# A change to a kernel

A Trainium2 kernel in raw Bass. Each change is traced through the code before it is run; then its result is given, and at the end why.

## The inputs

From the reference program:

~~~python
D_MODEL = 1024
BATCH = 1
SEQ = 512
DEPTH = 1
CHUNK = 64
EPS = 1e-6
NEG_INF = -1e30
ATT_HEADS = 8
ATT_HEAD_DIM = 64
ATT_WIDTH = ATT_HEADS * ATT_HEAD_DIM
LEFT_CHUNKS = 8
BAND_CHUNKS = LEFT_CHUNKS + 1
BAND = BAND_CHUNKS * CHUNK
REL_MAX = 128
REL_BUCKETS = (CHUNK - 1) + REL_MAX + 1
SSM_WIDTH = D_MODEL - ATT_WIDTH
SSM_GROUP = 16
SSM_GROUPS = SSM_WIDTH // SSM_GROUP
SSM_STATE = 64
MIX_WIDTH = ATT_WIDTH + SSM_WIDTH
IN_WIDTH = 3 * ATT_WIDTH + SSM_WIDTH
MEM_LEN = 256
MEM_HEADS = 4
MEM_HEAD_DIM = D_MODEL // MEM_HEADS
PEER_HEADS = 8
PEER_KEYS = 128
PEER_EXPERTS = PEER_KEYS * PEER_KEYS
PEER_TOPK = 16
PEER_QDIM = 256
PEER_BLOCK = 128
DEPTH_2 = 2
SSD_HEAD_DIM = 64
SSD_INNER = D_MODEL
SSD_HEADS = SSD_INNER // SSD_HEAD_DIM
SSD_GROUPS = 2
SSD_STATE = 128
SSD_CONV = 4
SSD_CHUNK = 128
SSD_XBC = SSD_INNER + 2 * SSD_GROUPS * SSD_STATE
MLA_HEADS = D_MODEL // 128
MLA_NOPE = 128
MLA_ROPE = 64
MLA_V = 128
MLA_Q_LORA = D_MODEL // 2
MLA_QBLOCK = 128
def setup_inputs(seed=0):
    out = dict(first_inputs(seed))
    for name, value in second_inputs(seed + 1).items():
        if name != "x":
            out[name + "_2"] = value
    return out
def setup_inputs(seed=0):
    import zlib
    import numpy as np
    out = dict(_drawn_inputs(seed))
    spreads = {}
    factors = {'att_q_g': 2.762,
     'ssm_lam_re': 33.251,
     'ssm_b_glu': 6.856,
     'norm_mem_g': 8.0,
     'norm_memkv_g': 7.022,
     'mem_q_g': 8.0,
     'mem_k_g': 8.0,
     'norm1_g_2': 3.117,
     'ssd_conv_b_2': 8.0,
     'ssd_d_2': 64.0,
     'ssd_norm_g_2': 23.997,
     'mla_q_norm_g_2': 8.0,
     'mla_kv_norm_g_2': 8.0,
     'gdn_norm_g_2': 8.0,
     'norm2_g_2': 2.867,
     'final_norm_g_2': 7.945}
    for name, (base, spread) in spreads.items():
        noise = np.random.default_rng([zlib.crc32(name.encode()), seed]).standard_normal(out[name].shape)
        drawn = base * np.exp(spread * noise) if base else spread * noise
        out[name] = jnp.asarray(drawn.astype(out[name].dtype))
    for name, factor in factors.items():
        out[name] = (out[name] * factor).astype(out[name].dtype)
    return out
~~~

## The kernel

This version passes the check below. Parts that the changes do not touch are left out, as marked.

~~~python
import math
from contextlib import ExitStack, contextmanager
import concourse.bass as bass
from concourse import mybir
F32 = mybir.dt.float32
F32R = mybir.dt.float32r
I32 = mybir.dt.int32
U32 = mybir.dt.uint32
ALU = mybir.AluOpType
ACT = mybir.ActivationFunctionType
AX = mybir.AxisListType
P = 128
T = 512
TT = T // P
D = 1024
DC = D // P
EPS = 1e-6
NEG = -1e30
SLOTS = 4
# ... lines 20 to 25 left out
ROOMS = (160, 160 + ROOM)
class Rooms:
    def __init__(self):
        self.turn, self.left = 0, None
    def enter(self, n):
        assert n <= ROOM
        first = ROOMS[self.turn % 2]
        self.turn += 1
        before, self.left = self.left, range(first, first + n)
        return self.left, before
ROOMS_NOW = [Rooms()]
@contextmanager
def stage(nc, names):
    names = names.split()
    numbers, before = ROOMS_NOW[0].enter(len(names))
# ... lines 41 to 49 left out
class Chain:
    def __init__(self, eng, sem):
        self.eng, self.sem, self.n = eng, sem, 0
# ... lines 53 to 69 left out
class Norm:
    NAMES = "squared_act squared_dve summed rooted inverse spread scaled high low"
    def __init__(self, nc, x, y, chunks, group, tools, width, gain, scratch, banks, pair=None, mean=True, parts=1):
        self.nc, self.x, self.chunks, self.group, self.width, self.gain = nc, x, chunks, group, width, gain
        self.scratch, self.banks, self.pair, self.mean, self.parts = scratch, banks, pair, mean, parts
        buffer, self.eps, self.ident, columns, _ = tools
        self.columns = columns[:, 0:1] if parts == 1 else columns[:, 1:3]
        self.y = scratch if pair else y
        self.groups = chunks // group
        self.tiles = x(0).shape[-1] // P
        n = self.groups * self.tiles * parts
        self.sums, self.root = banks[4][:, 0:n], buffer[:, 0:n]
# ... lines 82 to 91 left out
        nc.scalar.activation(self.root, self.sums, ACT.Sqrt, scale=1.0 / self.width if self.mean else 1.0, bias=self.eps)\
# ... lines 93 to 141 left out
    def beside(self, at, pace=1, source=None):
        self.at, self.pace, self.source = at, pace, source
        return self
    def step(self, i):
# ... lines 146 to 194 left out
class GroupNorm:
    NAMES = "squared added spread rooted inverse scaled high low"
    def __init__(self, nc, x, y, chunks, group, tools, width, gain, scratch, banks, at, pace=1, source=None, pair=None, ones=None):
        self.nc, self.x, self.y, self.chunks, self.group, self.width, self.gain = nc, x, y, chunks, group, width, gain
        self.scratch, self.banks, self.at, self.pace, self.source, self.pair = scratch, banks, at, pace, source, pair
        self.eps, self.ones = tools[1], tools[4] if ones is None else ones
        self.n = x(0).shape[-1]
    def take(self, sems):
        (self.squared, self.added, self.spread, self.rooted, self.inverse, self.scaled, self.high, self.low) = sems
# ... lines 204 to 248 left out
    def pool(self, pool):
        for c in range(self.chunks if self.pair else 0):
            pool.wait_ge(self.high, c + 1)
            self.nc.gpsimd.tensor_tensor(self.pair[1](c), self.y(c), self.pair[0](c).bitcast(F32), ALU.subtract).then_inc(self.low, 1)
class Split:
    NAMES = "high low"
    def __init__(self, nc, x, chunks, pair):
        self.nc, self.x, self.chunks, self.pair = nc, x, chunks, pair
    def take(self, sems):
        self.high, self.low = sems
    def act(self, act):
        for c in range(self.chunks):
            self.nc.scalar.copy(self.pair[0](c), self.x(c)).then_inc(self.high, 1)
    def pe(self, pe):
        pass
    def dve(self, dve):
        for c in range(self.chunks):
            dve.wait_ge(self.high, c + 1)
            self.nc.vector.tensor_tensor(self.pair[1](c), self.x(c), self.pair[0](c).bitcast(F32), ALU.subtract)\
                .then_inc(self.low, 1)
# ... lines 269 to 280 left out
class Weights:
    def __init__(self, nc, held, ring):
        def sem(name):
            return held.enter_context(nc.semaphore(name))
        self.nc, self.ring = nc, ring
        self.wH = held.enter_context(nc.sbuf_tensor("weight_high", [P, HIGHS, D], F32R))
        self.wL = held.enter_context(nc.sbuf_tensor("weight_low", [P, LOWS, D], F32R))
        self.loaded = [sem(f"weight{u}_loaded") for u in range(SLOTS)]
        self.high_made, self.used = sem("weight_high_made"), sem("weight_used")
        self.low_made = [sem(f"weight_low{u}_made") for u in range(LOWS)]
        self.loads = self.highs = self.lows = self.placed = 0
    def load(self, sp, w, at, kc):
        g, self.loads = self.loads, self.loads + 1
        if g >= SLOTS:
            self.wait_low(sp, g - SLOTS)
        sp.dma_start(self.ring[:, g % SLOTS, 0:kc * P], row(w, at)).then_inc(self.loaded[g % SLOTS], 16)
# ... lines 297 to 304 left out
    def split_low(self, eng, ops, kc, at=None):
# ... lines 306 to 311 left out
        ops.tensor_tensor(self.wL[:, g % LOWS, 0:kc * P], self.ring[:, g % SLOTS, 0:kc * P],
                          self.wH[:, g % HIGHS, 0:kc * P].bitcast(F32), ALU.subtract).then_inc(self.low_made[g % LOWS], 1)
# ... lines 314 to 320 left out
class Ahead:
    def __init__(self, weights, w, at, kc=DC):
        self.weights, self.w, self.at, self.kc = weights, w, at, kc
# ... lines 324 to 329 left out
    def low(self, eng, ops):
        for _ in range(2):
            self.weights.split_low(eng, ops, self.kc)
class Fold:
    NAMES = "high low squared added summed rooted inverse"
    def __init__(self, nc, x, chunks, gain, pair, rstd, tools, spare, bank):
        self.nc, self.x, self.chunks, self.gain, self.pair, self.rstd, self.bank = nc, x, chunks, gain, pair, rstd, bank
        _, self.eps, _, _, self.ones = tools
        self.n = x(0).shape[-1]
        self.squares = lambda c: spare[:, c % 2, 0:self.n]
    def take(self, sems):
        self.high, self.low, self.squared, self.added, self.summed, self.rooted, self.inverse = sems
    def act_split(self, act):
        for c in range(self.chunks):
            self.nc.scalar.activation(self.pair[0](c), self.x(c), ACT.Identity, scale=self.gain(c)).then_inc(self.high, 1)
    def dve_split(self, dve):
        for c in range(self.chunks):
            dve.wait_ge(self.high, c + 1)
            self.nc.vector.scalar_tensor_tensor(self.pair[1](c), self.x(c), self.gain(c), self.pair[0](c).bitcast(F32), ALU.mult,
                                                ALU.subtract).then_inc(self.low, 1)
# ... lines 350 to 355 left out
    def dve_add(self, dve):
        for c in range(1, self.chunks):
# ... lines 358 to 360 left out
            self.nc.vector.tensor_tensor(self.rstd, self.rstd, self.squares(c), ALU.add).then_inc(self.added, 1)
    def pe_sum(self, pe):
        pe.wait_ge(self.added, self.chunks - 1)
        self.nc.tensor.matmul(self.bank[:, 0:self.n], self.ones, self.rstd, start=True, stop=True).then_inc(self.summed, 1)
# ... lines 365 to 372 left out
class Normalised:
    NAMES = "scaled high low"
    def __init__(self, nc, fold, pair, room):
        self.nc, self.fold, self.pair, self.room, self.chunks = nc, fold, pair, room, fold.chunks
    def take(self, sems):
        self.scaled, self.high, self.low = sems
    def act(self, act, c):
        act.wait_ge(self.scaled, c + 1)
        self.nc.scalar.copy(self.pair[0](c), self.room(c)).then_inc(self.high, 1)
    def dve(self, dve, c):
        if c < self.chunks:
            self.nc.vector.scalar_tensor_tensor(self.room(c), self.fold.x(c), self.fold.gain(c), self.fold.rstd, ALU.mult, ALU.mult)\
                .then_inc(self.scaled, 1)
        if c > 0:
            dve.wait_ge(self.high, c)
            self.nc.vector.tensor_tensor(self.pair[1](c - 1), self.room(c - 1), self.pair[0](c - 1).bitcast(F32), ALU.subtract)\
                .then_inc(self.low, 1)
class Linear:
    def __init__(self, name, w, at, tiles, kc, x, steps, n=T, behind=None, fed=None, lag=False):
        self.fed, self.lag = fed, lag
        self.name, self.w, self.at, self.tiles, self.kc, self.x, self.steps, self.n, self.behind = \
            name, w, at, tiles, kc, x, steps, n, behind
def linears(nc, name, specs, weights, banks, pre=None, fold=None, fold_late=None, beside=None, spill=None, fill=None, ahead=None,
            norms=(), loads=None, begin=None):
# ... lines 397 to 399 left out
    with stage(nc, " ".join(pre_names + step_names + [f"{name}_moved"])) as (block, *sems):
# ... lines 401 to 405 left out
        tiles = []
# ... lines 407 to 413 left out
        def run_steps(eng, which, i, only=None):
# ... lines 415 to 435 left out
        def _(eng):
            for n, sp in enumerate(specs):
                if fill and n == 2:
                    eng.wait_ge(norms[0].low, norms[0].chunks)
# ... lines 440 to 499 left out
        def _(eng):
            if pre:
                pre.pe(eng)
            for i, (sp, f) in enumerate(tiles):
                maker = next((x for x in specs if x.name == sp.behind), None)
                weights.wait_low(eng, base + i)
                if i >= SLOTS:
                    before, b = tiles[i - SLOTS]
                    eng.wait_ge(before.bank_read, b + 1)
                for c in range(sp.kc):
                    if maker and f == 0:
                        eng.wait_ge(maker.done[-1], c + 1)
                    if sp.fed and f == 0:
                        eng.wait_ge(sp.fed.low, c + 1)
# ... lines 514 to 523 left out
        def _(eng):
# ... lines 525 to 535 left out
            if pre:
                eng.wait_ge(pre.low, pre.chunks)
# ... lines 538 to 555 left out
def part(t, f):
# ... lines 557 to 559 left out
def chunks_of(t, base=0, n=T):
    return lambda c: t[:, base + c, 0:n]
def rmsnorm(nc, name, x, y, chunks, group, tools, width, gain, scratch, banks, mean=True, parts=1, ahead=None):
    alone(nc, name, Norm(nc, x, y, chunks, group, tools, width, gain, scratch, banks, mean=mean, parts=parts), ahead)
def turn(nc, name, src, dst, chunks, tiles, banks, ident):
    with stage(nc, f"{name}_turned {name}_copied") as (block, turned, copied):
        @block.tensor
        def _(pe):
            for c in range(chunks):
                if c >= 4:
                    pe.wait_ge(copied, c - 3)
                for t in range(tiles):
                    last = nc.tensor.transpose(banks[c % 4][:, t * P:(t + 1) * P], src(c)[:, t * P:(t + 1) * P], ident)
                last.then_inc(turned, 1)
        @block.scalar
        def _(act):
            for c in range(chunks):
                act.wait_ge(turned, c + 1)
                nc.scalar.copy(dst[:, :, c * P:(c + 1) * P], banks[c % 4][:, 0:tiles * P].rearrange("p (t n) -> p t n", n=P))\
                    .then_inc(copied, 1)
class GateBeside:
    NAMES = "gate_scaled"
    def __init__(self, nc, weights, w, at, x, rstd, dst, bank, ahead):
        self.nc, self.weights, self.w, self.at, self.x, self.rstd, self.dst, self.bank, self.ahead = \
            nc, weights, w, at, x, rstd, dst, bank, ahead
        self.base = weights.placed
        weights.placed += DC
    def take(self, sems):
        self.scaled, = sems
# ... lines 589 to 593 left out
    def pe(self, pe, j):
        f, quarter = divmod(j, 4)
        if quarter == 0:
            self.weights.wait_low(pe, self.base + f)
            if f:
                pe.wait_ge(self.scaled, f)
# ... lines 600 to 604 left out
    def evict(self, dve, f):
        dve.wait_ge(self.weights.used, self.base + f + 1)
        self.nc.vector.tensor_tensor(self.dst(f), self.bank, self.rstd, ALU.mult).then_inc(self.scaled, 1)
# ... lines 608 to 625 left out
def attention(nc, name, heads, scores, keys, scale, bias, values, depth, place, out, banks, sc, pr, pt, stats, ident,
              aside=None, beside=None, packed=False, in_banks=False):
    jobs = [(h, q) for h in range(heads) for q in range(TT)]
    with stage(nc, f"{name}_scored {name}_masked {name}_max {name}_exp {name}_inv {name}_probs {name}_turned "
# ... lines 630 to 644 left out
        def _(pe):
            def turn(j):
                h, q = jobs[j]
                pe.wait_ge(normed, j + 1)
                if j >= 2:
                    pe.wait_ge(copied, j - 1)
                for k in range(keys(q)):
                    last = nc.tensor.transpose(banks[2 + j % 2][:, k * P:(k + 1) * P], pr[:, j % 3, k * P:(k + 1) * P], ident)
                last.then_inc(turned, 1)
# ... lines 654 to 682 left out
        def _(dve):
# ... lines 684 to 692 left out
            for j, (h, q) in enumerate(jobs):
# ... lines 694 to 698 left out
                if b is None:
                    nc.vector.tensor_scalar(sc[:, j % 2, 0:w], score_banks[j % 3][:, 0:w], scale, None, ALU.mult).then_inc(masked, 1)
# ... lines 701 to 755 left out
def double_angle(nc, link, s, c, tmp, times=3):
# ... lines 757 to 762 left out
def bc(ap, n):
    return ap.unsqueeze(2).to_broadcast([ap.shape[0], ap.shape[1], n])
HEADS1, HD1 = 8, 64
SSM_TILES = 16
# ... lines 767 to 771 left out
def first_block(nc, dram, psum, hT, scratch, ring, weights, rstd, tools, spare, ident, iota):
    banks = [psum[:, b, :] for b in range(8)]
    with ExitStack() as held:
        vec = held.enter_context(nc.sbuf_tensor("vec1", [P, whole(VEC1_N)], F32))[:, 0:VEC1_N]
        both = held.enter_context(ExitStack())
        def col(name, k=0):
            return vec[:, VEC1[name][0] + k:VEC1[name][0] + k + 1]
        def cols(name):
            return vec[:, VEC1[name][0]:VEC1[name][0] + VEC1[name][1]]
        def norm_to(high, low, gain):
            return Norm(nc, chunks_of(hT), None, DC, DC, tools, D, lambda c: col(gain, c), chunks_of(scratch), banks,
                        pair=(chunks_of(high), chunks_of(low)))
        def folded(x, gain, pair, rstd):
            return Fold(nc, x, DC, lambda c: col(gain, c), pair, rstd, tools, spare, banks[7])
        def scaled_to(dst, rstd, n=T):
            return [("dve", True, lambda f, ps, s: nc.vector.tensor_tensor(dst[:, f, 0:n], ps, rstd, ALU.mult))]
        qkT = both.enter_context(nc.sbuf_tensor("qkT", [P, 8, T], F32))
        def tokens(t):
            return t.rearrange("p a (k n) -> p (a k) n", n=MEM)
        mkT, memT = tokens(qkT[:, 0:4, :]), tokens(qkT[:, 4:8, :])
        def mix():
            with ExitStack() as phase:
# ... lines 794 to 800 stand in the diff
                        sp.dma_start(hT[:].rearrange("p c n -> p (c n)"), dram["xT"]).then_inc(loaded, 16)
                        sp.dma_start(vec, dram["vec1"]).then_inc(loaded, 16)
                        ahead = Ahead(weights, dram["w_in"], 0)
                        ahead.sp(sp)
                        sp.wait_ge(loaded, 32)
                    @block.vector
                    def _(dve):
                        for k in range(2):
# ... lines 809 to 831 stand in the diff
                              lambda h, q: [(qkT[half(h), h // 2, q * P:(q + 1) * P], qkT[half(h), 4 + h // 2, 0:(q + 1) * P])],
                              lambda q: q + 1, HD1 ** -0.5, lambda h, q: ssm.bias[:, h, 384 - 128 * q:512],
                              lambda h, k: vS[:, k, h * HD1:(h + 1) * HD1], HD1, half,
                              lambda h: mixT[half(h), h // 2, :], banks, *attention_memory(scratch, ring, spare), ident,
                              aside=ssm, in_banks=True)
                    state_space(nc, dram, ssm, col, uT, vS, banks, scratch, ring, hT)
                gated_unit(nc, dram, cols, uT, mixT, vS, banks, scratch, Ahead(weights, dram["w_mem_k"], 0), memT)
                with ExitStack() as out:
                    yH = out.enter_context(nc.sbuf_tensor("mixed_high", [P, DC, T], F32R))
                    yL = out.enter_context(nc.sbuf_tensor("mixed_low", [P, DC, T], F32R))
# ... lines 842 to 854 left out
        def memory():
            with ExitStack() as phase:
# ... lines 857 to 859 left out
                with ExitStack() as projection:
                    mvT = projection.enter_context(nc.sbuf_tensor("mvT", [P, 8, MEM], F32))
                    xH = projection.enter_context(nc.sbuf_tensor("mem_x_high", [P, DC, T], F32R))
                    xL = projection.enter_context(nc.sbuf_tensor("mem_x_low", [P, DC, T], F32R))
# ... lines 864 to 876 left out
                with ExitStack() as turning:
                    turned_probs = turning.enter_context(nc.sbuf_tensor("turned_probs", [P, SLOTS, 8 * P], F32))
                    attention(nc, "memory", 8,
                          lambda h, q: [(mqT[:, 2 * (h // 2) + c, q * P:(q + 1) * P], mkT[:, 2 * (h // 2) + c, :]) for c in range(2)],
                          lambda q: 2, 256 ** -0.5, lambda h, q: None,
                          lambda h, k: mv[:, k, h * P:(h + 1) * P], P, lambda h: slice(0, P),
                          lambda h: moT[:, h, :], banks, *attention_memory(scratch, turned_probs, spare), ident)
                with ExitStack() as out:
                    yH = out.enter_context(nc.sbuf_tensor("mem_y_high", [P, DC, T], F32R))
                    yL = out.enter_context(nc.sbuf_tensor("mem_y_low", [P, DC, T], F32R))
                    pair = (chunks_of(yH), chunks_of(yL))
                    pre = Split(nc, chunks_of(moT), DC, pair)
                    linears(nc, "mem_out", [Linear("mem_o", dram["w_mem_o"], 0, 8, DC, pair, add_steps(nc, hT), fed=pre)], weights,
                            banks, pre=pre, ahead=Ahead(weights, dram["w_peer_q"], 0))
        mix()
        memory()
        both.close()
# ... lines 894 to 900 stand in the diff
        self.nc, self.dram, self.cols = nc, dram, cols
        self.par = sb("ssm_par", [P, 13, N])
        self.mag = self.par[:, 2, :]
        self.turns_int = sb("turns_int", [P, N], I32)
        self.power = sb("power", [P, 9, 2, N])
        self.cre, self.cim, self.c1, self.c2 = (mixT[:, 4 + k, :].rearrange("p (n w) -> p n w", w=32) for k in range(4))
# ... lines 907 to 915 stand in the diff
    def loads(self, sp):
        for dst, name in ((self.cre, "c_re"), (self.cim, "c_im")):
            sp.dma_start(dst.rearrange("p a b -> p (a b)"), self.dram[name]).then_inc(self.loaded, 16)
        sp.dma_start(self.bre[:].rearrange("p a b -> p (a b)"), self.dram["b_re"]).then_inc(self.loaded, 16)
        sp.dma_start(self.bim[:].rearrange("p a b -> p (a b)"), self.dram["b_im"]).then_inc(self.loaded, 16)
        sp.wait_ge(self.fold.low, self.fold.chunks)
        sp.wait_ge(self.fold.added, self.fold.chunks - 1)
        sp.dma_start(self.bias[:].rearrange("p h n -> p (h n)"), self.dram["bias"]).then_inc(self.bias_loaded, 16)
    def act_at(self, act, i):
        step, lre, mag, sn, cs = (self.par[:, k, :] for k in range(5))
        if i == 1:
            self.nc.scalar.activation(step, self.cols("log_step"), ACT.Exp).then_inc(self.step_done, 1)
        if i == 3:
            act.wait_ge(self.angles, 2)
            self.nc.scalar.activation(mag, lre, ACT.Exp).then_inc(self.exps, 1)
# ... lines 931 to 934 left out
    def dve_at(self, dve, i):
        nc, cols = self.nc, self.cols
        step, lre, mag, sn, cs, tmp, turns, fr, fi, den, zr_, th, aim = (self.par[:, k, :] for k in range(13))
# ... lines 938 to 940 left out
        link = self.link
        if i == 2:
            dve.wait_ge(self.step_done, 1)
            link(v.tensor_tensor(th, cols("lam_im"), step, ALU.mult))
            v.tensor_tensor(lre, cols("lam_re"), step, ALU.mult).then_inc(self.angles, 1)
            sine(nc, link, th, turns, self.turns_int[:], sn, cs).then_inc(self.angles, 1)
# ... lines 947 to 949 left out
    def pool(self, pool):
        power, cre, cim, c1, c2, cols = self.power, self.cre, self.cim, self.c1, self.c2, self.cols
        step, lre, mag, sn, cs, tmp, turns, fr, fi, den, zr_, th, aim = (self.par[:, k, :] for k in range(13))
        g = self.nc.gpsimd
        link = Chain(pool, self.pool_step)
        pool.wait_ge(self.exps, 1)
        pool.wait_ge(self.sines, 2)
        for _ in range(3):
# ... lines 958 to 960 left out
            link(g.tensor_scalar(sn, tmp, 2.0, None, ALU.mult))
        link(g.tensor_tensor(den, cols("lam_re"), cols("lam_re"), ALU.mult))
        link(g.tensor_tensor(tmp, cols("lam_im"), cols("lam_im"), ALU.mult))
        g.tensor_tensor(den, den, tmp, ALU.add).then_inc(self.squared, 1)
        pool.wait_ge(self.squared, 1)
        link(g.tensor_scalar(power[:, 0, 0, :], cs, 1.0, None, ALU.mult))
        link(g.tensor_scalar(power[:, 0, 1, :], sn, 1.0, None, ALU.mult))
        for k in range(8):
            c_, s_, c2_, s2_ = power[:, k, 0, :], power[:, k, 1, :], power[:, k + 1, 0, :], power[:, k + 1, 1, :]
            link(g.tensor_tensor(tmp, s_, s_, ALU.mult))
            link(g.tensor_tensor(c2_, c_, c_, ALU.mult))
# ... lines 972 to 977 stand in the diff
        link(g.tensor_tensor(fr, zr_, cols("lam_re"), ALU.mult))
        link(g.tensor_tensor(tmp, aim, cols("lam_im"), ALU.mult))
        link(g.tensor_tensor(fr, fr, tmp, ALU.add))
        link(g.tensor_tensor(fi, aim, cols("lam_re"), ALU.mult))
        link(g.tensor_tensor(tmp, zr_, cols("lam_im"), ALU.mult))
        link(g.tensor_tensor(fi, fi, tmp, ALU.subtract))
        pool.wait_ge(self.inverse, 1)
        link(g.tensor_tensor(fr, fr, den, ALU.mult))
        link(g.tensor_tensor(fi, fi, den, ALU.mult))
        pool.wait_ge(self.loaded, 64)
        link(g.tensor_tensor(c1, cre, bc(fr, 32), ALU.mult))
        link(g.tensor_tensor(c2, cim, bc(fi, 32), ALU.mult))
        link(g.tensor_tensor(c1, c1, c2, ALU.subtract))
        link(g.tensor_tensor(cre, cre, bc(fi, 32), ALU.mult))
        link(g.tensor_tensor(cim, cim, bc(fr, 32), ALU.mult))
        link(g.tensor_tensor(c2, cre, cim, ALU.add))
        link(g.tensor_scalar(c2, c2, -1.0, None, ALU.mult))
# ... lines 995 to 1033 stand in the diff
        def _(sp):
            for f in range(4):
                sp.dma_start(glu[:, f, :], row(dram["w_glu"], f)).then_inc(glu_loaded, 16)
            sp.dma_start(hT[:].rearrange("p c n -> p (c n)"), dram["xT"]).then_inc(x_loaded, 16)
            sp.wait_ge(glu_loaded, 64)
            sp.wait_ge(x_loaded, 16)
        @block.tensor
        def _(pe):
            def project(i):
                g, k = divmod(i, 4)
                s = slice(32 * k, 32 * k + 32)
                if i >= 2:
                    pe.wait_ge(rotated, i - 1)
                nc.tensor.matmul(banks[2 * (i % 2)], bre[s, g, :], uT[s, g, :], start=True, stop=True)
                nc.tensor.matmul(banks[2 * (i % 2) + 1], bim[s, g, :], uT[s, g, :], start=True, stop=True).then_inc(b_ready, 1)
            project(0)
            project(1)
            for i in range(N):
                g, k = divmod(i, 4)
                if i + 2 < N:
                    project(i + 2)
                pe.wait_ge(products, i + 1)
                for n, c in enumerate((c1, cre, c2, c2)):
                    last = nc.tensor.matmul(banks[4 + g][32 * k:32 * k + 32, :], c[:, i, :], sets[i % 2][:, 4 + n, :],
                                            start=(n == 0), stop=(n == 3), skip_group_check=True)
                last.then_inc(y_ready, 1)
        @block.vector
        def _(dve):
# ... lines 1062 to 1075 stand in the diff
                m = mag[:, i:i + 1].to_broadcast([P, T])
                link(v.tensor_tensor_scan(w[:, 2, :], m, w[:, 0, :], 0.0, ALU.mult, ALU.add))
                v.tensor_tensor_scan(w[:, 3, :], m, w[:, 1, :], 0.0, ALU.mult, ALU.add).then_inc(scanned, 1)
            for g in range(4):
                dve.wait_ge(y_ready, 4 * g + 4)
                v.scalar_tensor_tensor(uT[:, g, :], uT[:, g, :], col("ssm_d", g), banks[4 + g], ALU.mult, ALU.add)\
                    .then_inc(summed, 1)
        @block.gpsimd
        def _(pool):
            for i in range(N):
# ... lines 1086 to 1096 stand in the diff
                act.wait_ge(summed, g + 1)
                nc.scalar.activation(uT[:, g, :], uT[:, g, :], ACT.Gelu).then_inc(activated, 1)
def gated_unit(nc, dram, cols, uT, mixT, glu, banks, scratch, ahead, memT):
    bglu = cols("b_glu")
    with stage(nc, "glu_done gate_ready gated memory_loaded") as (block, done, gate, gated, memory_loaded):
        @block.sync
        def _(sp):
            ahead.sp(sp)
            sp.dma_start(memT.rearrange("p c n -> p (c n)"), dram["memT"]).then_inc(memory_loaded, 16)
            sp.wait_ge(memory_loaded, 16)
# ... lines 1107 to 1124 left out
        def _(dve):
            for f in range(4):
                dve.wait_ge(gate, f + 1)
                nc.vector.tensor_tensor(mixT[:, 4 + f, :], uT[:, f, :], scratch[:, f, :], ALU.mult).then_inc(gated, 1)
# ... lines 1129 to 1136 left out
def experts(nc, dram, hT, folded, scaled_to, rstd, weights, scratch, banks, ident, iota, spare):
    with ExitStack() as held:
        def sb(name, shape, dt=F32):
            return held.enter_context(nc.sbuf_tensor(name, shape, dt))
# ... lines 1141 to 1145 left out
        with ExitStack() as projection:
            xH = projection.enter_context(nc.sbuf_tensor("peer_x_high", [P, DC, T], F32R))
            xL = nc.alloc_sbuf_tensor_at("peer_x_low", [P, DC, T], F32R, offset=behind_keys)
# ... lines 1149 to 1154 left out
def choose_and_dot(nc, dram, weights, xnH, xnL, iota, room, qT, keys, hT, scratch, banks, ident, spare, rstd):
# ... lines 1156 to 1159 left out
    with ExitStack() as held:
        def sb(name, shape, dt=F32):
            return held.enter_context(nc.sbuf_tensor(name, shape, dt))
        A = sb("dot_act", [P, 4, T])
        first, second, gateT = spare[:, 0, :], spare[:, 1, :], rstd
# ... lines 1165 to 1180 left out
        with stage(nc, "spilled scored kept dve_step logits exps gates_ready turned laid hot used tokens_done block_filled "
# ... lines 1182 to 1185 left out
            def _(sp):
                sp.dma_start(dram["stream"], hT[:].rearrange("p c n -> p (c n)")).then_inc(spilled, 16)
# ... lines 1188 to 1304 left out
            def _(dve):
# ... lines 1306 to 1323 left out
                def choose(t):
# ... lines 1325 to 1342 left out
                    v.tensor_tensor(gate, top[:], top[:, :, 0:1].to_broadcast([P, PH, TOP]), ALU.subtract).then_inc(logits, 1)
# ... lines 1344 to 1355 left out
                    v.tensor_tensor(gate, gate, bc(sums, TOP), ALU.mult).then_inc(gates_ready, 1)
# ... lines 1357 to 1373 left out
class Fetched:
    def __init__(self, nc, held):
        self.A, self.G = [held.enter_context(nc.sbuf_tensor(n, [P, HELD, T], F32)) for n in ("activations", "gates_in")]
        self.a_in = [held.enter_context(nc.semaphore(f"act{u}_loaded")) for u in range(HELD)]
        self.g_in = [held.enter_context(nc.semaphore(f"gate{u}_loaded")) for u in range(HELD)]
# ... lines 1379 to 1385 left out
def combine(nc, dram, weights, fetched, hT, banks, rope, ahead):
# ... lines 1387 to 1389 left out
    with ExitStack() as held:
        def sb(name, shape, dt=F32):
            return held.enter_context(nc.sbuf_tensor(name, shape, dt))
        aH, aL = sb("act_high", [P, 2, T], F32R), sb("act_low", [P, 2, T], F32R)
        with stage(nc, "weighed act_high_ready act_low_ready summed added refilled " + rope.NAMES) as (
# ... lines 1395 to 1399 left out
            def _(sp):
                for n in range(4):
                    fetch(sp, n)
                for n in range(PK):
# ... lines 1404 to 1408 left out
                    if n == 4:
                        sp.dma_start(hT[:].rearrange("p c n -> p (c n)"), dram["stream"]).then_inc(refilled, 16)
# ... lines 1411 to 1436 left out
            def _(dve):
# ... lines 1438 to 1443 left out
                for n in range(PK):
# ... lines 1445 to 1447 left out
                    v.tensor_tensor(aL[:, n % 2, :], A[:, n % HELD, :], aH[:, n % 2, :].bitcast(F32), ALU.subtract).then_inc(act_low, 1)
# ... lines 1449 to 1453 left out
                for d in range(DC):
# ... lines 1455 to 1458 left out
                    v.tensor_tensor(hT[:, d, :], hT[:, d, :], banks[d], ALU.add).then_inc(added, 1)
# ... lines 1460 to 1465 left out
DT_ROWS, BETA_ROWS, A_ROWS = 0, 32, 64
SSD_HEADS, GDN_HEADS = 16, 8
GDN_SCALE = 128 ** -0.5
class RopeTables:
    NAMES = "positions_loaded reduced sines_done dve_step"
    def __init__(self, nc, dram, const, cosT, sinT, vecs, scratch):
        self.nc, self.dram, self.const, self.cosT, self.sinT, self.vecs = nc, dram, const, cosT, sinT, vecs
        self.turns_int, self.pos = scratch[:, 3, :].bitcast(I32), scratch[:, 0, :].bitcast(I32)
        self.ang, self.turns, self.tmp = scratch[:, 1, :], scratch[:, 2, :], scratch[:, 4, :]
# ... lines 1475 to 1486 left out
    def dve_at(self, dve, n):
# ... lines 1488 to 1493 left out
        if n == 18:
            sine(self.nc, self.link, self.ang, self.turns, self.turns_int, self.sinT, self.cosT).then_inc(self.reduced, 1)
# ... lines 1496 to 1510 left out
def second_block(nc, dram, psum, hT, scratch, ring, weights, rstd, tools, spare, ones, ident):
    banks = [psum[:, b, :] for b in range(8)]
    with ExitStack() as held:
        def sb(name, shape, dt=F32):
            return held.enter_context(nc.sbuf_tensor(name, shape, dt))
# ... lines 1516 to 1524 left out
        xH = sb("x_high", [P, DC, T], F32R)
        xL = sb("x_low", [P, DC, T], F32R)
# ... lines 1527 to 1533 left out
        def col(name, k=0):
            return vec[:, bass.ds(VEC2[name][0] + k, 1)]
# ... lines 1536 to 1538 left out
        def scaled_to(dst):
            return ("dve", True, lambda f, ps, s: nc.vector.tensor_tensor(part(dst, f), ps, rstd, ALU.mult))
# ... lines 1541 to 1548 left out
        def folded(gain):
            return Fold(nc, chunks_of(hT), DC, lambda c: col(gain, c), xn, rstd, tools, spare, banks[7])
        def gate_and_out(name, n, y, mixT, fed=None, home=scratch):
            gate = Linear(f"{name}_gate", dram["w_gate"], layer * 24 + 8 * n, 8, DC, xn,
                          [scaled_to(home), act_in(home, ACT.Sigmoid)])
            if n == 2:
                steps = [("dve", True, lambda f, ps, s: nc.vector.tensor_tensor(part(mixT, f), part(home, f), ps, ALU.mult))]
            else:
                steps = [("dve", True, lambda f, ps, s: nc.vector.tensor_tensor(part(home, f), part(home, f), ps, ALU.mult)),
# ... lines 1558 to 1560 left out
        for layer in range(LAYERS):
            vec = vecs[:, layer]
            yT = hT
            with ExitStack() as mix:
                room = mix.enter_context(nc.sbuf_tensor(f"gdn_v{layer}", [P, whole(8 * (T + 3))], F32))
                vT = room[:, 0:8 * (T + 3)].rearrange("p (c n) -> p c n", n=T + 3)
# ... lines 1567 to 1569 left out
                mix.enter_context(nc.sbuf_tensor(f"mixed_offset{layer}", [P, 480], F32))
                mixT = mix.enter_context(nc.sbuf_tensor(f"mixed{layer}", [P, 8, T], F32))
# ... lines 1572 to 1612 left out
            with ExitStack() as mlp:
                halves = [[mlp.enter_context(nc.sbuf_tensor(f"up_{n}{k}_{layer}", [P, 8, T], F32R)) for n in ("high", "low")]
# ... lines 1615 to 1617 left out
                def up(q):
                    high, low = halves[q % 2]
# ... lines 1620 to 1627 left out
class NarrowRows:
    NAMES = "shifted magnitude logs rates beta_ready dve_step rows_ready turned copied"
    def __init__(self, nc, small, cum, smallN, cumN, col, ones, banks, ident, scratch, at, source):
        self.nc, self.small, self.cum, self.dst, self.col, self.ones, self.banks, self.ident = \
            nc, small, cum, (smallN, cumN), col, ones, banks[5:7], ident
        self.x, self.neg_abs, self.e, self.rate = scratch[:, 7, :], scratch[:, 4, :], scratch[:, 5, :], scratch[:, 6, 0:1]
        self.at, self.source = at, source
# ... lines 1635 to 1659 left out
    def dve_at(self, dve, i):
        v = self.nc.vector
        x, e, small, cum, ones = self.x, self.e, self.small, self.cum, self.ones
# ... lines 1663 to 1693 left out
def duality(nc, dram, layer, xn, yT, xdt, ahead, z_steps, small, cum, smallN, cumN, col, cst, ones, ring, weights, rstd, banks, ident, scratch, acc):
    with ExitStack() as held:
        def sb(name, shape, dt=F32):
            return held.enter_context(nc.sbuf_tensor(f"{name}_{layer}", shape, dt))
# ... lines 1698 to 1711 left out
        with stage(nc, "turned scaled b_turned b_copied cb_done cb_copied row_spread last_copied exps dve_step ends_ready") as (
                block, turned, scaled, b_turned, b_copied, cb_done, cb_copied, spread, last_copied, exps, dve_step, ends):
            @block.tensor
            def _(pe):
                for j in range(8):
                    t, half = divmod(j, 2)
# ... lines 1718 to 1748 left out
            def _(dve):
                v = nc.vector
                link = Chain(dve, dve_step)
                for j in range(8):
                    t, half = divmod(j, 2)
# ... lines 1754 to 1855 left out
def latent_attention(nc, dram, layer, qT, latents, yT, xn, col, cst, ones, weights, rstd, banks, ident, scratch, tools, spare, cosT, sinT):
    with ExitStack() as held:
        def sb(name, shape, dt=F32):
            return held.enter_context(nc.sbuf_tensor(f"{name}_{layer}", shape, dt))
        rotated = sb("mla_rotated", [P, 4, T])
# ... lines 1861 to 1864 left out
        with ExitStack() as up:
            qH, qL = [up.enter_context(nc.sbuf_tensor(f"mla_cq_{n}{layer}", [P, 4, T], F32R)) for n in ("high", "low")]
            kH, kL = [up.enter_context(nc.sbuf_tensor(f"mla_ckv_{n}{layer}", [P, 2, T], F32R)) for n in ("high", "low")]
# ... lines 1868 to 1871 left out
            def scaled(dst, r):
# ... lines 1873 to 1919 left out
def delta_rule(nc, dram, psum, layer, yT, vT, small, cum, smallN, cumN, col, cst, ones, ring, weights, rstd, banks, ident, scratch, tools,
               spare, xn, fold, acc, hT, ahead):
    B4 = 4
    with ExitStack() as held:
        def sb(name, shape, dt=F32):
            return held.enter_context(nc.sbuf_tensor(f"{name}_{layer}", shape, dt))
# ... lines 1926 to 1933 left out
        with ExitStack() as projection:
            squares = projection.enter_context(nc.sbuf_tensor(f"gdn_squares{layer}", [P, 8, T], F32))
            qk = Linear("gdn_qk", dram["w_gdn_in"], layer * 17 + 1, 8, DC, xn,
# ... lines 1937 to 1965 left out
        for hb in range(2):
            heads = [4 * hb + x for x in range(B4)]
            g0 = A_ROWS + 4 * hb
            b0 = BETA_ROWS + 4 * hb
# ... lines 1970 to 2051 left out
                    def turn(x):
                        if x:
                            pe.wait_ge(v_scaled, x)
                            pe.wait_ge(k_scaled, x)
                        for n, src in enumerate((vT[:, heads[x]], xp[:, 4 + heads[x] // 2])):
                            for t in range(TT):
                                s = slice(t * P, (t + 1) * P)
                                last = nc.tensor.transpose(banks[6 + n][:, s], src[:, s], ident)
                        last.then_inc(turned, 1)
# ... lines 2061 to 2185 left out
        def sb(name, shape, dt=F32):
            return held.enter_context(nc.sbuf_tensor(name, shape, dt))
        ROOMS_NOW[0] = Rooms()
        psum = held.enter_context(nc.psum_tensor("banks", [P, 8, 512], F32))
        hT = sb("hT", [P, DC, T])
        scratch = sb("scratch", [P, 8, T])
        ring = sb("ring", [P, SLOTS, 8 * P])
        spare = sb("spare", [P, 2, T])
        ones = sb("ones", [P, P])
# ... lines 2195 to 2197 left out
        ident = sb("ident", [P, P])
        iota = sb("iota", [P, PK])
        rstd = sb("rstd", [P, T])[:]
        weights = Weights(nc, held, ring)
        tools = (roots, eps, ident[:], columns, ones[:])
# ... lines 2203 to 2223 left out
        banks = [psum[:, b, :] for b in range(8)]
# ... lines 2225 to 2257 left out
    d["w_in"] = _tiles(a["w_in"][0])
# ... lines 2259 to 2281 left out
                 att_k_g=_cols(np.tile(a["att_k_g"][0], 2)), lam_re=state(a["ssm_lam_re"][0]),
# ... lines 2283 to 2295 left out
    at = np.cumsum([0, 1024, 1536, 16, 512, 256, 64, 2048, 1024, 8, 8, 3072])
    part = lambda l, n: a["w_in"][l][:, at[n]:at[n + 1]]
# ... lines 2298 to 2359 left out
    dram = {n[3:]: nc.dram_tensor(n, v.shape, mybir.dt.from_np(v.dtype), kind="ExternalInput").ap()
            for n, v in arrays.items()}
# ... lines 2362 to 2368 left out
~~~

## The check

Each version is built for the chip and then run in the instruction-level simulator with its race detector on. The run must end, and the outputs must be finite and agree with the reference within bounds. A version can fail by a data race, a semaphore race, a deadlock, NaN or inf, wrong values, a read of memory that it has not written, or a refusal by the build. The simulator fills memory that was never written with NaN and refuses most reads of bytes that still belong to an earlier tile.

## Change 1, to the kernel above

~~~diff
--- before.py
+++ after.py
@@ -794,7 +794,7 @@
                 uT = phase.enter_context(nc.sbuf_tensor("uT", [P, 4, T], F32))
                 vS = phase.enter_context(nc.sbuf_tensor("vS", [P, TT, 512], F32))
                 mixT = phase.enter_context(nc.sbuf_tensor("mixT", [P, 8, T], F32))
-                halves = mixT[:, 0, 0:P]
+                halves = vS[:, 2, 0:P]
                 with stage(nc, "inputs_loaded") as (block, loaded):
                     @block.sync
                     def _(sp):
@@ -809,23 +809,21 @@
                             nc.vector.memset(halves[64 * k:64 * k + 64, 64 * k:64 * k + 64], 1.0)
                             nc.vector.memset(halves[64 * k:64 * k + 64, 64 - 64 * k:128 - 64 * k], 0.0)
                 tables = phase.enter_context(ExitStack())
-                ssm = StateTables(nc, tables, dram, col, cols, mixT, hT)
-                with ExitStack() as projection:
-                    xH = projection.enter_context(nc.sbuf_tensor("mix_x_high", [P, DC, T], F32R))
-                    xL = projection.enter_context(nc.sbuf_tensor("mix_x_low", [P, DC, T], F32R))
-                    vT = projection.enter_context(nc.sbuf_tensor("vT", [P, 4, T], F32))
-                    x = (chunks_of(xH), chunks_of(xL))
-                    fold = folded(chunks_of(hT), "mix_g", x, rstd)
-                    ssm.fold = fold
-                    qk = Linear("mix_qk", dram["w_in"], 0, 8, DC, x, scaled_to(qkT, rstd), fed=fold)
-                    norm_qk = GroupNorm(nc, chunks_of(qkT), chunks_of(qkT), 8, 1, tools, HD1, lambda c: col("att_q_g" if c < 4 else "att_k_g"),
-                                        chunks_of(scratch), banks, 2, source=qk, ones=halves)
-                    linears(nc, "mix_in", [qk, Linear("mix_v", dram["w_in"], 8, 4, DC, x, scaled_to(vT, rstd)),
-                                           Linear("mix_u", dram["w_in"], 12, 4, DC, x, scaled_to(uT, rstd))],
-                            weights, banks, fold=fold, norms=[norm_qk, ssm], loads=ssm.loads)
-                    turn(nc, "mix_v", chunks_of(vT), vS, 4, TT, banks, ident)
+                ssm = StateTables(nc, tables, dram, col, cols, mixT, hT, vS)
+                vT = mixT[:, 0:4, :]
+                xH, xL = ssm.pair()
+                x = (chunks_of(xH), chunks_of(xL))
+                fold = folded(chunks_of(hT), "mix_g", x, rstd)
+                ssm.fold = fold
+                qk = Linear("mix_qk", dram["w_in"], 0, 8, DC, x, scaled_to(qkT, rstd), fed=fold)
+                norm_qk = GroupNorm(nc, chunks_of(qkT), chunks_of(qkT), 8, 1, tools, HD1, lambda c: col("att_q_g" if c < 4 else "att_k_g"),
+                                    chunks_of(scratch), banks, 2, source=qk, ones=halves)
+                linears(nc, "mix_in", [qk, Linear("mix_v", dram["w_in"], 8, 4, DC, x, scaled_to(vT, rstd)),
+                                       Linear("mix_u", dram["w_in"], 12, 4, DC, x, scaled_to(uT, rstd))],
+                        weights, banks, fold=fold, norms=[norm_qk, ssm], loads=ssm.loads)
+                turn(nc, "mix_v", chunks_of(vT), vS, 4, TT, banks, ident)
                 with tables:
-                    ssm.turns(tables, scratch)
+                    ssm.turns(scratch)
                     def half(h):
                         return slice(64 * (h % 2), 64 * (h % 2) + 64)
                     attention(nc, "band", HEADS1,
@@ -894,7 +892,7 @@
         experts(nc, dram, hT, lambda pair: folded(chunks_of(hT), "peer_g", pair, rstd), scaled_to, rstd, weights, scratch, banks, ident, iota, spare)
 class StateTables:
     NAMES = "c_loaded step_done angles_ready exps_done sines_done dve_step bias_loaded pool_step squared inverse"
-    def __init__(self, nc, held, dram, col, cols, mixT, hT):
+    def __init__(self, nc, held, dram, col, cols, mixT, hT, vS):
         def sb(name, shape, dt=F32):
             return held.enter_context(nc.sbuf_tensor(name, shape, dt))
         N = SSM_TILES
@@ -907,9 +905,17 @@
         self.bre = sb("bre", [P, 4, 128])
         self.bim = sb("bim", [P, 4, 128])
         self.bias = hT
-    def turns(self, held, scratch):
-        self.Er = held.enter_context(self.nc.sbuf_tensor("Er", [P, SSM_TILES, T], F32))
-        self.Ei = held.enter_context(self.nc.sbuf_tensor("Ei", [P, SSM_TILES, T], F32))
+        self.big = vS[:, 0:2, :].rearrange("p a b -> p (a b)")
+        half = 4 * 2 * N * (T // 2)
+        self.x_at = [nc.sbuf_base + half + k * half // 2 for k in range(2)]
+        self.E = sb("turns", [P, 2, 2, N, T // 2])
+        self.first_half, self.second_half = self.E[:, 0], self.E[:, 1]
+    def pair(self):
+        return tuple(self.nc.alloc_sbuf_tensor_at(f"mix_x_{part}", [P, DC, T], F32R, offset=at)
+                     for part, at in zip(("high", "low"), self.x_at))
+    def turns(self, scratch):
+        E = self.E
+        self.Er, self.Ei = (lambda i: E[:, :, 0, i, :]), (lambda i: E[:, :, 1, i, :])
         self.big = scratch[:, 0:2, :].rearrange("p a b -> p (a b)")
     def take(self, sems):
         self.loaded, self.step_done, self.angles, self.exps, self.sines, self.dve_step, self.bias_loaded, self.pool_step, self.squared, self.inverse = sems
@@ -972,6 +978,10 @@
             link(g.tensor_tensor(c2_, c2_, tmp, ALU.subtract))
             link(g.tensor_tensor(s2_, s_, c_, ALU.mult))
             link(g.tensor_scalar(s2_, s2_, 2.0, None, ALU.mult))
+        link(g.memset(self.first_half[:, 0, :, 0:1], 1.0))
+        link(g.memset(self.first_half[:, 1, :, 0:1], 0.0))
+        for k in range(self.EARLY):
+            self.double(g, link, k)
         link(g.tensor_tensor(zr_, mag, cs, ALU.mult))
         link(g.tensor_scalar(zr_, zr_, -1.0, None, ALU.add))
         link(g.tensor_tensor(aim, mag, sn, ALU.mult))
@@ -995,39 +1005,44 @@
         link(g.tensor_scalar(cre, c1, -1.0, None, ALU.mult))
         pool.wait_ge(self.bias_loaded, 16)
         g.memset(self.bias[0:64, :, 448:512], NEG)
-    LAST = 8
+    EARLY, LAST, ACT_FROM = 7, 8, 13
     def batch(self, k):
         return min(SSM_TILES, 1024 >> k)
+    def double(self, ops, link, k, before=None):
+        n, m = 1 << k, self.batch(k)
+        first = self.first_half
+        tmp = self.big[:, 0:m * n].rearrange("p (m n) -> p m n", n=n)
+        for t0 in range(0, SSM_TILES, m):
+            t = slice(t0, t0 + m)
+            c_, s_ = bc(self.power[:, k, 0, t], n), bc(self.power[:, k, 1, t], n)
+            if before:
+                before(t0 + m)
+            for which, op in ((0, ALU.subtract), (1, ALU.add)):
+                new = first[:, which, t, n:2 * n] if k < self.LAST else self.second_half[:, which, t, :]
+                link(ops.tensor_tensor(tmp, first[:, 1 - which, t, 0:n], s_, ALU.mult))
+                if k < self.LAST:
+                    link(ops.tensor_tensor(new, first[:, which, t, 0:n], c_, ALU.mult))
+                link(ops.tensor_tensor(new, new, tmp, op))
     def rotations(self, eng, ops, step, scaled):
-        N, power, Er, Ei, big = SSM_TILES, self.power, self.Er, self.Ei, self.big
         link = Chain(eng, step)
-        link(ops.memset(Er[:, :, 0:1], 1.0))
-        link(ops.memset(Ei[:, :, 0:1], 0.0))
-        for k in range(self.LAST + 1):
-            n, m = 1 << k, self.batch(k)
-            tmp = big[:, 0:m * n].rearrange("p (m n) -> p m n", n=n)
-            for t0 in range(0, N, m):
-                t = slice(t0, t0 + m)
-                c_, s_ = bc(power[:, k, 0, t], n), bc(power[:, k, 1, t], n)
-                if k == self.LAST:
-                    eng.wait_ge(scaled, 2 * (t0 + m))
-                for old, other, new, op in ((Er, Ei, Er, ALU.subtract), (Ei, Er, Ei, ALU.add)):
-                    link(ops.tensor_tensor(tmp, other[:, t, 0:n], s_, ALU.mult))
-                    if k < self.LAST:
-                        link(ops.tensor_tensor(new[:, t, n:2 * n], old[:, t, 0:n], c_, ALU.mult))
-                    link(ops.tensor_tensor(new[:, t, n:2 * n], new[:, t, n:2 * n], tmp, op))
+        for k in range(self.EARLY, self.LAST):
+            self.double(ops, link, k)
+        self.double(ops, link, self.LAST, lambda tiles: eng.wait_ge(scaled, 2 * tiles))
     def act_aside(self, act, j, step, scaled):
-        k, n = self.LAST, 1 << self.LAST
-        if j == 19:
-            act.wait_ge(step, 2 + sum(6 * (SSM_TILES // self.batch(x)) for x in range(k)))
-        for t in (2 * (j - 19), 2 * (j - 19) + 1) if 19 <= j < 27 else ():
-            for E in (self.Er, self.Ei):
-                self.nc.scalar.activation(E[:, t, n:2 * n], E[:, t, 0:n], ACT.Copy, scale=self.power[:, k, 0, t:t + 1]).then_inc(scaled, 1)
+        k, j = self.LAST, j - self.ACT_FROM
+        if j == 0:
+            act.wait_ge(step, sum(6 * (SSM_TILES // self.batch(x)) for x in range(self.EARLY, k)))
+        for t in (2 * j, 2 * j + 1) if 0 <= j < SSM_TILES // 2 else ():
+            for which in range(2):
+                self.nc.scalar.activation(self.second_half[:, which, t, :], self.first_half[:, which, t, :], ACT.Copy,
+                                          scale=self.power[:, k, 0, t:t + 1]).then_inc(scaled, 1)
 def state_space(nc, dram, tables, col, uT, glu, banks, scratch, ring, hT):
     N = SSM_TILES
     mag, Er, Ei, cre, c1, c2, bre, bim = (tables.mag, tables.Er, tables.Ei, tables.cre, tables.c1, tables.c2, tables.bre,
                                           tables.bim)
     sets = [scratch[:], ring[:].rearrange("p s (two n) -> p (s two) n", two=2)]
+    def by_half(x):
+        return x.rearrange("p (a n) -> p a n", a=2)
     with stage(nc, "b_ready turned_in scanned products y_ready y_summed y_activated dve_step glu_loaded x_loaded") as (
             block, b_ready, rotated, scanned, products, y_ready, summed, activated, dve_step, glu_loaded, x_loaded):
         @block.sync
@@ -1062,14 +1077,15 @@
             v = nc.vector
             link = Chain(dve, dve_step)
             for i in range(N):
-                w, b0, b1 = sets[i % 2], banks[2 * (i % 2)], banks[2 * (i % 2) + 1]
+                w, b0, b1 = sets[i % 2], by_half(banks[2 * (i % 2)]), by_half(banks[2 * (i % 2) + 1])
+                w0, w1 = (by_half(w[:, k, :]) for k in range(2))
                 dve.wait_ge(b_ready, i + 1)
-                v.tensor_tensor(w[:, 0, :], b0, Er[:, i, :], ALU.mult)
-                v.tensor_tensor(w[:, 1, :], b1, Er[:, i, :], ALU.mult)
-                link(v.tensor_tensor(b1, b1, Ei[:, i, :], ALU.mult))
-                v.tensor_tensor(b0, b0, Ei[:, i, :], ALU.mult)
-                link(v.tensor_tensor(w[:, 0, :], w[:, 0, :], b1, ALU.add))
-                v.tensor_tensor(w[:, 1, :], w[:, 1, :], b0, ALU.subtract).then_inc(rotated, 1)
+                v.tensor_tensor(w0, b0, Er(i), ALU.mult)
+                v.tensor_tensor(w1, b1, Er(i), ALU.mult)
+                link(v.tensor_tensor(b1, b1, Ei(i), ALU.mult))
+                v.tensor_tensor(b0, b0, Ei(i), ALU.mult)
+                link(v.tensor_tensor(w0, w0, b1, ALU.add))
+                v.tensor_tensor(w1, w1, b0, ALU.subtract).then_inc(rotated, 1)
                 if i >= 2:
                     dve.wait_ge(products, i - 1)
                 dve.wait_ge(rotated, i + 1)
@@ -1086,11 +1102,11 @@
                 pool.wait_ge(scanned, i + 1)
                 if i >= 2:
                     pool.wait_ge(y_ready, i - 1)
-                w = sets[i % 2]
-                nc.gpsimd.tensor_tensor(w[:, 4, :], w[:, 2, :], Er[:, i, :], ALU.mult)
-                nc.gpsimd.tensor_tensor(w[:, 5, :], w[:, 3, :], Ei[:, i, :], ALU.mult)
-                nc.gpsimd.tensor_tensor(w[:, 6, :], w[:, 3, :], Er[:, i, :], ALU.mult)
-                nc.gpsimd.tensor_tensor(w[:, 7, :], w[:, 2, :], Ei[:, i, :], ALU.mult).then_inc(products, 1)
+                w = [by_half(sets[i % 2][:, k, :]) for k in range(8)]
+                nc.gpsimd.tensor_tensor(w[4], w[2], Er(i), ALU.mult)
+                nc.gpsimd.tensor_tensor(w[5], w[3], Ei(i), ALU.mult)
+                nc.gpsimd.tensor_tensor(w[6], w[3], Er(i), ALU.mult)
+                nc.gpsimd.tensor_tensor(w[7], w[2], Ei(i), ALU.mult).then_inc(products, 1)
         @block.scalar
         def _(act):
             for g in range(4):
~~~

### Trace

1. Hunks in order.
- `halves` moves from `mixT[:, 0, 0:P]` to `vS[:, 2, 0:P]`.
- The `projection` stack goes. `vT` becomes `mixT[:, 0:4, :]`, `xH, xL` come from `ssm.pair()`, and `turns` loses `held`.
- `StateTables.__init__` takes `vS`.
- New: `self.big` on `vS[:, 0:2, :]`, tensor `turns` `[P, 2, 2, N, T // 2]`, `x_at`, `pair()` by `alloc_sbuf_tensor_at`. `Er` and `Ei` become lambdas.
- `pool` gains two memsets and `double` for k = 0..6 on GpSimd, on the `pool_step` chain.
- `double` is factored out, `rotations` keeps k = 7 and 8, and `act_aside` starts at j = 13 with a new wait on `step`.
- `state_space` gains `by_half`.
- The VectorE and GpSimd products use `[P, 2, 256]` views.

2. Addresses. `half = 4 * 2 * 16 * 256` = 32768 bytes and `turns` is 65536 bytes, so `second_half` is bytes 32768..65535. `x_at` is base + 32768 and base + 49152. Each x tensor is 8 × 512 × 4 = 16384 bytes, so the pair covers `second_half` exactly. This assumes `nc.sbuf_base`, read on the line before `sb("turns", ...)`, is where `turns` starts. `bre` and `bim` before it are 2048 bytes each; alignment padding by the allocator is not printed, and the Trainium skill does not say.

3. Space. During `mix_in` the old code held xH, xL and vT, 40 KiB; the new code holds `turns`, 64 KiB. During `band` the old code held `Er` and `Ei`, 64 KiB, on top of the same tensors. The new peak equals that old peak.

4. `halves` and `vS`. The memsets write `vS[:, 2, 0:128]` in stage `inputs_loaded`, and `norm_qk` reads it as `ones` in `mix_in`. `big` is `vS[:, 0:2, :]`, 1024 elements, disjoint from row 2. `turn` overwrites `vS` from the stage `mix_v_turned mix_v_copied`, a later block. `turns(scratch)` repoints `big` before `rotations` runs, so the values in `vS` are not clobbered during attention.

5. `vT` on `mixT[:, 0:4]`. Does it collide with the SSM tables? `cre, cim, c1, c2` are `mixT[:, 4 + k, :]`, rows 4..7. `vT` is written by `scaled_to(vT, rstd)` in `mix_in` and read by `turn`. Attention writes `mixT[half(h), h // 2, :]`, rows 0..3, one stage after `turn`. `halves` has left row 0, which removes the one overlap inside `mix_in`.

6. Early doubling on GpSimd. `batch(k) = min(16, 1024 >> k)` is 16 for k = 0..6.
- k = 0: n = 1, `tmp` has 16 elements, writes column 1 from column 0, which the memsets set to 1 and 0.
- k = 3: n = 8, writes columns 8..15 from 0..7.
- k = 6: n = 64, `tmp` has 16 × 64 = 1024 elements, the whole of `big`; writes 64..127.

Each k writes `tmp` before it reads it. `power[:, k]` for 1 ≤ k ≤ 6 comes from the loop just above on the same `link`, and `power[:, 0]` from the two `tensor_scalar` lines before that loop, on the same `link` too. The Trainium skill, "GPSIMD Engine Reference", warns that consecutive Pool instructions are no barrier between cores. Every new instruction here is wrapped in `link(...)`, and each is elementwise within a partition. The body of `Chain` is left out. The local `tmp` in `double` does not rebind the `tmp` of `pool`.

7. Does the early doubling touch the live x pair? For k < `LAST`, `new` is `first[:, which, t, n:2 * n]`, all inside bytes 0..32767. Only `first_half` is written while xH and xL are in use. The chain grows by 2 + 7 × 6 = 44 increments. The `pool_step` total is about 120, against a VectorE chain of 98 in the old `rotations`. The Trainium skill does not say what the largest semaphore value is.

8. Late doubling. k = 7: n = 128, m = 8, two batches of 6 links, 12 in all; writes columns 128..255, and `tmp` is 1024 elements of `scratch[:, 0:2]`. `act_aside` waits for `sum(6 * (16 // batch(x)) for x in range(7, 8))` = 12. The old constant 2 counted the memsets, which left this chain. The old sum was 2 + 42 + 12 = 56, the same point in the sequence. So ScalarE reads `first_half` only after it is complete.

9. k = 8. m = 4, n = 256, batches t0 = 0, 4, 8, 12, with waits `scaled >= 8, 16, 24, 32`. ScalarE jobs 13..20 handle tiles (0, 1) to (14, 15), at two increments per tile, four per job. After job 14 the count is 8 (tiles 0..3); after job 20 it is 32. The arithmetic matches the old code: real = first[0]·c − first[1]·s, imaginary = first[1]·c + first[0]·s, with the c factor applied by the ScalarE `Copy`.

10. Does moving the wait from j = 19 to j = 13 deadlock? `step` reaches 12 with no wait on ScalarE inside `double`, since `before` is None for k = 7. `power` is complete from `mix_in`. The engine that runs `rotations`, and its position in `attention`, are in lines left out. On the printed lines no cycle forms.

11. First access to `second_half`. Those bytes were last written under the names `mix_x_high` and `mix_x_low`. Who writes them as `turns` before a read? `activation(self.second_half[:, which, t, :], ...)` writes all 256 columns for both `which` and all 16 tiles. The only earlier-looking read is `tensor_tensor(new, new, tmp, op)` at k = 8, and it stands behind `eng.wait_ge(scaled, 2 * tiles)`. The last readers of the x pair are the `mix_in` matmuls, two stages earlier. No line reads `turns` as a whole. One oddity remains: `turns` is allocated before the pair that overlaps it and is written again afterwards. The printed `peer_x_low` line uses the same allocation call, but how the builder treats this overlap is not printed.

12. Views in `state_space`. `E[:, :, 0, i, :]` is `[P, 2, 256]` with an outer step of 2 × 16 × 256 = 8192 elements. The Trainium skill, "SBUF — State Buffer", states that a step of 32768 elements overflows the 16-bit field; 8192 fits and stays within the 16384-element row. Index a = 0 gives times 0..255 and a = 1 gives 256..511, matching `by_half` of a 512-wide row. Each VectorE product has one PSUM tensor input at most: `b0` or `b1` with `Er(i)` or `Ei(i)` from SBUF. GpSimd touches only SBUF: `w[4]..w[7]` from `w[2]`, `w[3]`. For i = 0, 7, 15 the sets are 0, 1, 1, with waits and increments unchanged.

13. Is the name `w` disturbed? The VectorE loop keeps `w = sets[i % 2]` for the scans and adds `w0, w1`. The GpSimd loop rebinds its own local `w`, with no printed later use as a tensor.

14. Weighing. Counts, shapes, byte ranges and arithmetic all agree with the old version, and no fault follows from the printed lines. The riskiest new access is the k = 8 read of `second_half` over the former x pair, closed by `eng.wait_ge(scaled, 2 * tiles)` after the full ScalarE write. The residual risks are the overlap handling of `alloc_sbuf_tensor_at`, the value of `nc.sbuf_base`, and the unseen placement of job 13. The version is expected to pass.

Verdict before the run: it passes the check (chance of passing: 69 in 100).

### Result

The version passed the check. It also gave the right result on a Trainium2 chip.

## Why change 1 passed

A near version read memory that it had not written, or went out of bounds:

~~~text
RuntimeError: Attempt to read data for sbuf tensor turns_1190 (id: 33) accessed memory that's potentially conflicting with
  - turns_first (line 899, 
~~~

From that version to this one (the hunks that bear on the fault; 2 others are left out):

~~~diff
--- before.py
+++ after.py
@@ -812,19 +812,17 @@
                 ssm = StateTables(nc, tables, dram, col, cols, mixT, hT, vS)
                 vT = mixT[:, 0:4, :]
-                with ExitStack() as projection:
-                    xH = projection.enter_context(nc.sbuf_tensor("mix_x_high", [P, DC, T], F32R))
-                    xL = projection.enter_context(nc.sbuf_tensor("mix_x_low", [P, DC, T], F32R))
-                    x = (chunks_of(xH), chunks_of(xL))
-                    fold = folded(chunks_of(hT), "mix_g", x, rstd)
-                    ssm.fold = fold
-                    qk = Linear("mix_qk", dram["w_in"], 0, 8, DC, x, scaled_to(qkT, rstd), fed=fold)
-                    norm_qk = GroupNorm(nc, chunks_of(qkT), chunks_of(qkT), 8, 1, tools, HD1, lambda c: col("att_q_g" if c < 4 else "att_k_g"),
-                                        chunks_of(scratch), banks, 2, source=qk, ones=halves)
-                    linears(nc, "mix_in", [qk, Linear("mix_v", dram["w_in"], 8, 4, DC, x, scaled_to(vT, rstd)),
-                                           Linear("mix_u", dram["w_in"], 12, 4, DC, x, scaled_to(uT, rstd))],
-                            weights, banks, fold=fold, norms=[norm_qk, ssm], loads=ssm.loads)
-                    turn(nc, "mix_v", chunks_of(vT), vS, 4, TT, banks, ident)
+                xH, xL = ssm.pair()
+                x = (chunks_of(xH), chunks_of(xL))
+                fold = folded(chunks_of(hT), "mix_g", x, rstd)
+                ssm.fold = fold
+                qk = Linear("mix_qk", dram["w_in"], 0, 8, DC, x, scaled_to(qkT, rstd), fed=fold)
+                norm_qk = GroupNorm(nc, chunks_of(qkT), chunks_of(qkT), 8, 1, tools, HD1, lambda c: col("att_q_g" if c < 4 else "att_k_g"),
+                                    chunks_of(scratch), banks, 2, source=qk, ones=halves)
+                linears(nc, "mix_in", [qk, Linear("mix_v", dram["w_in"], 8, 4, DC, x, scaled_to(vT, rstd)),
+                                       Linear("mix_u", dram["w_in"], 12, 4, DC, x, scaled_to(uT, rstd))],
+                        weights, banks, fold=fold, norms=[norm_qk, ssm], loads=ssm.loads)
+                turn(nc, "mix_v", chunks_of(vT), vS, 4, TT, banks, ident)
                 with tables:
-                    ssm.turns(tables, scratch)
+                    ssm.turns(scratch)
                     def half(h):
                         return slice(64 * (h % 2), 64 * (h % 2) + 64)
@@ -909,10 +907,13 @@
         self.bias = hT
         self.big = vS[:, 0:2, :].rearrange("p a b -> p (a b)")
-        self.turns_at = nc.sbuf_base
-        self.first_half = sb("turns_first", [P, 2, N, T // 2])
-    def turns(self, held, scratch):
-        assert self.nc.sbuf_base == self.turns_at + 4 * 2 * SSM_TILES * (T // 2)
-        self.second_half = held.enter_context(self.nc.sbuf_tensor("turns_second", [P, 2, SSM_TILES, T // 2], F32))
-        E = self.nc.alloc_sbuf_tensor_at("turns", [P, 2, 2, SSM_TILES, T // 2], F32, offset=self.turns_at)
+        half = 4 * 2 * N * (T // 2)
+        self.x_at = [nc.sbuf_base + half + k * half // 2 for k in range(2)]
+        self.E = sb("turns", [P, 2, 2, N, T // 2])
+        self.first_half, self.second_half = self.E[:, 0], self.E[:, 1]
+    def pair(self):
+        return tuple(self.nc.alloc_sbuf_tensor_at(f"mix_x_{part}", [P, DC, T], F32R, offset=at)
+                     for part, at in zip(("high", "low"), self.x_at))
+    def turns(self, scratch):
+        E = self.E
         self.Er, self.Ei = (lambda i: E[:, :, 0, i, :]), (lambda i: E[:, :, 1, i, :])
         self.big = scratch[:, 0:2, :].rearrange("p a b -> p (a b)")
~~~

The change could most easily have broken on the name under which the rotation table's bytes are written and then read. The near version wrote the two halves into separate tensors, `sb("turns_first", ...)` and `turns_second`. It then laid a third tensor over both, `alloc_sbuf_tensor_at("turns", ..., offset=self.turns_at)`, and read it through `Er` and `Ei`. No printed line writes under `turns`, so the simulator refused the read of `turns_1190` as conflicting with `turns_first`. The message names tensors only; the reader is likely the first `Er(i)` product in `state_space`.

The deciding rule comes from the check and the message: for most reads in the simulator, the bytes must have been last written under the tensor that reads them. A stage boundary does not satisfy it.

Here `self.first_half, self.second_half = self.E[:, 0], self.E[:, 1]` makes both halves views of `turns`, so writer and reader are one tensor. The overlay moved to the x pair, 2 × 16384 bytes over `second_half`, bytes 32768..65535. `Fold` writes the pair under its own names before the matmuls read it. ScalarE then rewrites all of `second_half` as `turns`, and the k = 8 add reads it behind `eng.wait_ge(scaled, 2 * tiles)`.

The refusal concerns names over the same addresses, so the near version likely held the right bytes; no run of it on a chip is shown.

The trace in hindsight. One count in step 7 is false: the chain in the old `rotations` had 2 + 42 + 12 + 16 = 72 links, not 98, and its engine is not printed, as step 10 says. The verdict did not rest on that count. Step 11 decided it by asking who writes `second_half` as `turns` before a read. The trace did not put the same question to `first_half`, the half the near version's message names; steps 6 and 7 cover its writes without noting that it is a view of `turns`. Steps 2, 6, 10 and 11 rested on unprinted matter: `nc.sbuf_base`, the body of `Chain`, the placement of `rotations` and job 13, and the overlap handling. The pass settles the deadlock, overlap and semaphore-size doubts for this build, and the chip run gave the right result.

To carry over. When a change overlays SBUF tensors with `alloc_sbuf_tensor_at`, check for every read that the bytes were last written under the tensor being read. A table filled in two phases should be one tensor with views, with the short-lived tensor as the overlay and its bytes rewritten in full afterwards.
